# A change to a kernel

A Trainium2 kernel in Tile for eight cores. Each change is traced through the code before it is run; then its result is given, and at the end why.

## The inputs

From the reference program:

~~~python
D_MODEL = 1024
BATCH = 1
SEQ = 1024
DEPTH = 1
D_MIX = D_MODEL
D_ATTN = D_MIX // 2
D_POOL = D_MIX - D_ATTN
HEAD_DIM = 64
N_Q_HEADS = D_ATTN // HEAD_DIM
N_KV_HEADS = 2
Q_PER_KV = N_Q_HEADS // N_KV_HEADS
D_KV = N_KV_HEADS * HEAD_DIM
WINDOW = 128
BLOCK = 128
N_BUCKETS = 32
MAX_DISTANCE = 128
POOL_WINDOWS = (2, 4, 8, 16)
N_POOL_GROUPS = len(POOL_WINDOWS)
POOL_GROUP = D_POOL // N_POOL_GROUPS
D_IN = 2 * D_ATTN + 2 * D_KV + 2 * D_POOL
EPS = 1e-6
NEG = -1e30
CHUNK = 64
N_PREV_CHUNKS = 8
BAND_CHUNKS = N_PREV_CHUNKS + 1
N_HEADS = 16
D_ATTN_2 = N_HEADS * HEAD_DIM
D_CONV = D_MODEL
CONV_WIDTH = 3
MAX_REL = 256
D_FF = 4 * D_MODEL
N_BRANCHES = 2
NEG_INF = -1e30
_drawn_inputs = setup_float32
def setup_float32(seed=0):
    out = dict(first_inputs(seed))
    for name, value in second_inputs(seed + 1).items():
        if name != "x":
            out[name + "_2"] = value
    return out
def setup_float32(seed=0):
    import zlib
    import numpy as np
    out = dict(_drawn_inputs(seed))
    spreads = {}
    factors = {'attn_sink': 8.0,
     'q_norm_g_2': 8.0,
     'k_norm_g_2': 8.0,
     'rel_bias_2': 3.345,
     'conv_b_2': 7.381,
     'b_gate_2': 8.0}
    for name, (base, spread) in spreads.items():
        noise = np.random.default_rng([zlib.crc32(name.encode()), seed]).standard_normal(out[name].shape)
        drawn = base * np.exp(spread * noise) if base else spread * noise
        out[name] = __import__('jax').numpy.asarray(drawn.astype(out[name].dtype))
    for name, factor in factors.items():
        out[name] = (out[name] * factor).astype(out[name].dtype)
    return out
def setup_inputs():
    return {k: jnp.asarray(v).astype(jnp.bfloat16) for k, v in setup_float32(0).items()}
~~~

## The kernel

This version passes the check below.

~~~python
import math
import ml_dtypes
import numpy as np
import concourse.bass as bass
from concourse import mybir
from concourse.libnrt import PhysicalAddress, get_dma_mask_from_physical, logical_to_physical_core_id
BF = mybir.dt.bfloat16
F32 = mybir.dt.float32
ACT = mybir.ActivationFunctionType
ALU = mybir.AluOpType
AX = mybir.AxisListType
NEG = -1e30
EPS = 1e-6
CORES = ("core_a", "core_b", "hbm")
def input_shard_spec():
    return {
        "rel_bias_2": (CORES, None),
        "conv_w_2": (None, CORES),
        "conv_b_2": (CORES,),
        "w_up_2": (None, CORES),
        "w_down_2": (CORES, None),
    }
def _bucket(rel):
    n = np.abs(rel)
    nf = np.maximum(n, 1).astype(np.float64)
    large = 8 + np.floor(np.log(nf / 8) / math.log(16) * 8 + 1e-9).astype(np.int64)
    large = np.minimum(large, 15)
    return np.where(rel > 0, 16, 0) + np.where(n < 8, n, large)
def _onehot():
    t = np.zeros((33, 512), np.float32)
    for i in range(511):
        rel = i - 255
        if abs(rel) <= 128:
            t[int(_bucket(np.array(rel))), i] = 1.0
        else:
            t[32, i] = NEG
    return t.astype(ml_dtypes.bfloat16)
def _pool_mats():
    t = np.zeros((8, 144, 512), np.float32)
    for c in range(8):
        for g, w in enumerate((2, 4, 8, 16)):
            left = w // 2
            right = w - 1 - left
            for i in range(128):
                s = c * 128 + i
                lo, hi = max(s - left, 0), min(s + right + 1, 1024)
                for j in range(lo, hi):
                    t[c, j - c * 128 + 8, g * 128 + i] += 1.0 / (hi - lo)
                t[c, i + 8, g * 128 + i] -= 1.0
    return t.astype(ml_dtypes.bfloat16)
def _edge_mask():
    t = np.zeros((8, 128, 2), np.float32)
    t[0, :, 0] = -NEG
    t[7, :, 1] = -NEG
    return t
def _blob():
    return np.eye(128, dtype=np.float32).astype(ml_dtypes.bfloat16)
class _InOrder:
    def __init__(self, tc, eng, dep):
        self.tc, self.eng, self.dep, self.on, self.last = tc, eng, dep, False, None
    def __getattr__(self, name):
        fn = getattr(self.eng, name)
        def call(*args, **kw):
            i = fn(*args, **kw)
            if name not in ("dma_start", "partition_id") and hasattr(i, "ins"):
                if self.on and self.last is not None:
                    self.tc.add_manual_dep(i.ins, self.last, self.dep, reason="issue order")
                self.last = i.ins.name
            return i
        return call
def kernel(tc, ins, outs):
    nc = tc.nc
    issue_dep = mybir.DependencyInfo(mybir.DependencyClass.NoSync, mybir.DependencyReason.DATA)
    V, S, G, T = (_InOrder(tc, e, issue_dep) for e in (nc.vector, nc.scalar, nc.gpsimd, nc.tensor))
    SP = nc.sync
    def in_order(on):
        for e in (V, S, T):
            e.on = on
    groups = [list(range(8))]
    blob_d = nc.inline_tensor(_blob(), name="blob_c")
    oneh_d = nc.inline_tensor(_onehot(), name="oneh_c")
    emask_d = nc.inline_tensor(_edge_mask(), name="emask_c")
    cblob_d = nc.inline_tensor(_pool_mats(), name="cblob_c")
    sync_dep = mybir.DependencyInfo(mybir.DependencyClass.Sync, mybir.DependencyReason.DATA)
    def after(a, b):
        tc.add_manual_dep(a.ins, b.ins.name, sync_dep, reason="order")
    def behind(a, b):
        tc.add_manual_dep(a.ins, b.ins.name, issue_dep, reason="issue order")
        return a
    pid = SP.partition_id()
    gp = G.partition_id()
    x_in = ins["x"][0]
    w_in = ins["w_in"][0].rearrange("(k p) f -> p k f", p=128)
    w_in2 = ins["w_in_2"].rearrange("(k p) f -> p k f", p=128)
    w_gate = ins["w_gate_2"].rearrange("(k p) f -> p k f", p=128)
    from contextlib import ExitStack
    with ExitStack() as es:
        cst = es.enter_context(tc.sbuf_pool(name="cst", bufs=1))
        wp = es.enter_context(tc.sbuf_pool(name="wp", bufs=8))
        pool = {}
        def psum(name):
            if pool:
                pool["cm"].__exit__(None, None, None)
            pool["cm"] = tc.psum_pool(name=name, bufs=2, reuse_waits="tile")
            pool["ps"] = pool["cm"].__enter__()
            pool["mm"] = {"ps1": 3, "ps2": 4, "ps3": 8}[name]
        psum("ps1")
        b1cm = tc.sbuf_pool(name="b1", bufs=1)
        b1 = b1cm.__enter__()
        def mm(name="mm"):
            return pool["ps"].tile([128, 512], F32, name=name, tag="mm", bufs=pool["mm"])
        def big(name="S"):
            return pool["ps"].tile([128, 2, 512], F32, name=name, tag="S")
        def one(name="S1"):
            return pool["ps"].tile([128, 512], F32, name=name, tag="S1", bufs=4)
        uh = b1.tile([128, 512], BF, name="uh")
        V.memset(uh[:], 0.0)
        def warm(n):
            p = mm("warm")
            for _ in range(n):
                T.matmul(p[:], uh[:, 0:128], uh[:], start=True, stop=True)
        def trp(name="tr"):
            return pool["ps"].tile([128, 8, 128], BF, name=name, tag="mm", bufs=pool["mm"])
        def flat(ap):
            return ap.rearrange("p a b -> p (a b)")
        def skew(t, row, n):
            a = t[row:row + 1, :]
            return bass.AP(a.tensor, a.offset + 127, [list(a.ap[0]), [-1, 128], [1, n]])
        xb = [b1.tile([128, 1024], BF, name=f"x{j}") for j in (0, 2)]
        x_own = cst.tile([128, 1024], BF, name="x_own")
        xb.insert(1, x_own)
        blk = [(pid + 7) % 8, pid, (pid + 1) % 8]
        SP.dma_start(out=x_own[:], in_=x_in[bass.ds(pid * 128, 128), :])
        grow = b1.tile([65, 1024], BF, name="grow")
        S.dma_start(out=grow[0:1, :], in_=ins["pre_norm_g"][0:1, :])
        blob = cst.tile([128, 128], BF, name="blob")
        S.dma_start(out=blob[:], in_=blob_d[:])
        oneh = cst.tile([33, 512], BF, name="oneh")
        S.dma_start(out=oneh[:], in_=oneh_d[:])
        ident = blob[:, 0:128]
        relb = b1.tile([33, 8], BF, name="relb")
        V.memset(relb[32:33, :], 1.0)
        S.dma_start(out=relb[0:32, :], in_=ins["rel_bias"][:, :])
        G.dma_start(out=grow[32:33, :], in_=ins["post_norm_g"][0:1, :])
        G.dma_start(out=grow[64:65, :], in_=ins["norm1_g_2"].rearrange("(a f) -> a f", a=1))
        rows = b1.tile([28, 128], BF, name="rows")
        G.dma_start(out=rows[20:28, :], in_=ins["norm2_g_2"].rearrange("(k p) -> k p", p=128))
        sink = b1.tile([128, 8], BF, name="sink")
        G.dma_start(out=sink[:], in_=ins["attn_sink"][0:1, :].to_broadcast([128, 8]))
        em = b1.tile([128, 2], F32, name="em")
        G.dma_start(out=em[:], in_=emask_d[bass.ds(gp, 1), :, :].rearrange("a p c -> (a p) c"))
        for j in (0, 2):
            SP.dma_start(out=xb[j][:], in_=x_in[bass.ds(blk[j] * 128, 128), :])
        cblob = b1.tile([128, 512], BF, name="cblob")
        cblob2 = b1.tile([128, 512], BF, name="cblob2")
        V.memset(cblob2[:], 0.0)
        loads = []
        def load(out, in_, dep=None):
            d = SP.dma_start(out=out, in_=in_)
            if dep is not None:
                after(d, dep)
            elif len(loads) >= 3:
                after(d, loads[-3])
            loads.append(d)
            return d
        gTr, cTr, aTr = (cst.tile([128, 8, 128], BF, name=n) for n in ("gTr", "cTr", "aTr"))
        brow = grow[0:1, :]
        in0 = wp.tile([128, 8, 768], BF, name="in0", tag="w")
        for c in range(2):
            load(in0[:, c * 4:c * 4 + 4, 0:512], w_in[:, c * 4:c * 4 + 4, 0:512])
        load(in0[:, :, 512:768], w_in[:, :, 512:768])
        in1 = wp.tile([128, 8, 512], BF, name="in1", tag="w")
        load(in1[:, 0:4, :], w_in[:, 0:4, 1280:1792])
        in_order(True)
        ones = cst.tile([65, 128], BF, name="ones")
        V.memset(ones[:], 1.0)
        mhalf = cst.tile([128, 8], F32, name="mhalf")
        V.memset(mhalf[:], -0.5)
        actw = b1.tile([1, 1], F32, name="actw")
        S.activation(actw[:], mhalf[0:1, 0:1], ACT.Exp)
        pows = []
        def rstd_of(ss, n, d, name, pool):
            ms = pool.tile([128, n], F32, name=name + "ms")
            V.tensor_scalar(ms[:], ss, 1.0 / d, EPS, ALU.mult, ALU.add)
            r = pool.tile([128, n], F32, name=name + "r")
            pows.append(G.tensor_tensor(r[:], ms[:], mhalf[:, 0:n], ALU.pow))
            return r
        def bcast(i):
            ps_ = [one("pgb") for _ in range(2)]
            for n in range(2):
                T.matmul(ps_[n][:], ones[32 * i:32 * i + 1, :], grow[32 * i:32 * i + 1, n * 512:(n + 1) * 512], start=True, stop=True)
            return ps_
        def bcast_out(ps_, t, copy):
            for n in range(2):
                copy(t[:, n * 512:(n + 1) * 512], ps_[n][:])
            return t
        for _ in range(3):
            T.matmul(mm("warm")[:, 0:8], uh[:, 0:128], uh[:, 0:8], start=True, stop=True)
        for _ in range(3):
            T.matmul(one("warm")[:, 0:8], uh[:, 0:128], uh[:, 0:8], start=True, stop=True)
        gpre = bcast_out(bcast(0), b1.tile([128, 1024], BF, name="gpre"), lambda o, i: V.tensor_scalar(o, i, 32.0, None, ALU.mult))
        pe = mm("pe")
        T.matmul(pe[0:8, :], relb[:], oneh[:], start=True, stop=True)
        er1 = b1.tile([8, 512], BF, name="er1")
        warm(5)
        hT1 = b1.tile([128, 8, 384], BF, name="hT1")
        rr = {}
        ssb = b1.tile([128, 1], F32, name="ssb")
        for j in (1, 0, 2):
            ss = b1.tile([128, 1], F32, name=f"ss{j}")
            junk = b1.tile([128, 1024], BF, name=f"junk{j}", tag="junk")
            w = 512 if j == 1 else 1024
            S.activation(junk[:, 0:w], xb[j][:, 0:w], ACT.Square, accum_out=ss[:])
            if j == 1:
                V.tensor_tensor_reduce(out=junk[:, 512:1024], in0=x_own[:, 512:1024], in1=x_own[:, 512:1024], scale=1.0, scalar=1024 * EPS,
                                       op0=ALU.mult, op1=ALU.add, accum_out=ssb[:])
            rr[j] = ss
        hs = {}
        own_ss = b1.tile([128, 1], F32, name="own_ss")
        def r_of(j):
            if j == 1:
                ms = own_ss
                V.tensor_tensor(ms[:], rr[j][:], ssb[:], ALU.add)
            else:
                ms = b1.tile([128, 1], F32, name=f"n1{j}ms")
                V.tensor_scalar(ms[:], rr[j][:], 1024 * EPS, None, ALU.add)
            rr[j] = b1.tile([128, 1], F32, name=f"n1{j}r")
            pows.append(G.tensor_tensor(rr[j][:], ms[:], mhalf[:, 0:1], ALU.pow))
            hs[j] = b1.tile([128, 1024], BF, name=f"h{j}", tag="h", bufs=2)
        def h_of(j, n):
            h = hs[j]
            sl = slice(n * 512, n * 512 + 512)
            p = trp()
            V.scalar_tensor_tensor(out=h[:, sl], in0=xb[j][:, sl], scalar=rr[j][:, 0:1], in1=gpre[:, sl], op0=ALU.mult, op1=ALU.mult)
            for k in range(4):
                T.transpose(p[:, k, :], h[:, n * 512 + k * 128:n * 512 + (k + 1) * 128], ident)
            (V.tensor_copy if (j, n) == (2, 1) else S.copy)(hT1[:, n * 4:n * 4 + 4, j * 128:(j + 1) * 128], p[:, 0:4, :])
        qT1 = b1.tile([128, 4, 128], BF, name="qT1")
        def q_of(g, between=None):
            pq = one("pq")
            for t in range(2):
                if t == 1 and between:
                    between()
                for k in range(8):
                    T.matmul(pq[:, t * 128:(t + 1) * 128], in0[:, k, (2 * g + t) * 128:(2 * g + t + 1) * 128],
                             hT1[:, k, 128:256], start=(k == 0), stop=(k == 7))
            return pq
        def q_out(g, pq):
            pq4 = pq[:, 0:256].rearrange("p (a b) -> p a b", a=2)
            for e in range(2):
                V.tensor_scalar(qT1[64 * g:64 * g + 64, e::2, :], pq4[64 * e:64 * e + 64], -0.125, None, ALU.mult)
        r_of(1)
        V.tensor_scalar(er1[:], pe[0:8, :], -1.0, None, ALU.mult)
        T1 = b1.tile([128, 8, 384], BF, name="T1", tag="T1")
        bg_r = ins["b_gate_2"].rearrange("(a r p) -> a r p", a=2, r=8)
        rb2 = b1.tile([2, 513], BF, name="rb2")
        for c in range(2):
            for t in (2 * c, 2 * c + 1):
                for g in range(2):
                    if c == 0 or g == 0:
                        SP.dma_start(out=T1[:, t * 2 + g, :], in_=skew(er1, g * 4 + t, 384))
            if c == 0:
                load(in1[:, 4:8, :], w_in[:, 4:8, 1280:1792])
                SP.dma_start(out=rb2[:], in_=ins["rel_bias_2"][:, :])
        SP.dma_start(out=cblob[:], in_=cblob_d[bass.ds(pid, 1), 0:128, :].rearrange("a p c -> (a p) c"))
        SP.dma_start(out=cblob2[0:16, :], in_=cblob_d[bass.ds(pid, 1), 128:144, :].rearrange("a p c -> (a p) c"))
        in2 = wp.tile([128, 8, 1024], BF, name="in2", tag="w")
        for c in range(2):
            load(in2[:, c * 4:c * 4 + 4, 0:512], w_in[:, c * 4:c * 4 + 4, 768:1280])
        plw = b1.tile([128, 4, 128], BF, name="plw")
        SP.dma_start(out=plw[:], in_=ins["pool_w"][0].rearrange("g c d -> c g d"))
        for c in range(2):
            load(in2[:, c * 4:c * 4 + 4, 512:1024], w_in[:, c * 4:c * 4 + 4, 1792:2304])
        wout1 = wp.tile([128, 8, 1024], BF, name="wout1", tag="w")
        wo_r = ins["w_out"][0].rearrange("(k p) f -> p k f", p=128)
        for c in (0, 2, 4, 6):
            wout_load = load(wout1[:, c:c + 2, :], wo_r[:, c:c + 2, :])
        SP.dma_start(out=brow, in_=ins["b_gate_2"][1024:2048].rearrange("(a f) -> a f", a=1))
        w2 = wp.tile([128, 8, 7, 128], BF, name="w2", tag="w")
        seg = [0, 1024, 2048, 3072, 4096, 5120]
        for s in range(3):
            load(w2[:, :, s, :], w_in2[:, :, bass.ds(pid * 128 + seg[s], 128)])
        h_of(1, 0)
        r_of(0)
        h_of(1, 1)
        h_of(0, 0)
        pq0 = q_of(0)
        r_of(2)
        h_of(0, 1)
        def last_blocks():
            h_of(2, 0)
            h_of(2, 1)
        pq1 = q_of(1, last_blocks)
        for t in range(2, 4):
            behind(G.dma_start(out=T1[:, t * 2 + 1, :], in_=skew(er1, 4 + t, 384)), pows[-1])
        behind(G.dma_start(out=rows[0:8, :], in_=bg_r[1]), pows[-1])
        behind(G.dma_start(out=rows[8:12, :], in_=ins["pool_scale"][0].rearrange("(k p) -> k p", p=128)), pows[-1])
        behind(G.dma_start(out=rows[12:15, :], in_=ins["conv_w_2"][:, :]), pows[-1])
        behind(G.dma_start(out=rows[15:16, :], in_=ins["conv_b_2"].rearrange("(k p) -> k p", p=128)), pows[-1])
        behind(G.dma_start(out=rows[16:18, :], in_=bg_r[:, bass.ds(gp, 1), :].rearrange("a r p -> (a r) p")), pows[-1])
        for i, nm in ((18, "q_norm_g_2"), (19, "k_norm_g_2")):
            for hh in range(2):
                behind(G.dma_start(out=rows[i:i + 1, hh * 64:hh * 64 + 64], in_=ins[nm].rearrange("(k p) -> k p", k=1)), pows[-1])
        q_out(0, pq0)
        q_out(1, pq1)
        pk = mm("pk")
        for k in range(8):
            T.matmul(pk[:, 0:384], in0[:, k, 512:640], hT1[:, k, :], start=(k == 0), stop=(k == 7))
        kT1 = b1.tile([128, 384], BF, name="kT1")
        S.copy(kT1[:], pk[:, 0:384])
        pv = mm("pv")
        for j in range(3):
            for k in range(8):
                T.matmul(pv[:, j * 128:(j + 1) * 128], hT1[:, k, j * 128:(j + 1) * 128], in0[:, k, 640:768], start=(k == 0), stop=(k == 7))
        v1 = b1.tile([128, 3, 128], BF, name="v1")
        S.copy(flat(v1[:]), pv[:, 0:384])
        sinkf = b1.tile([128, 4, 2], F32, name="sinkf")
        def t1_edges(c):
            for e, o in ((0, 0), (1, 256)):
                V.tensor_scalar(T1[:, c * 4:c * 4 + 4, o:o + 128], T1[:, c * 4:c * 4 + 4, o:o + 128], em[:, e:e + 1], None, ALU.add)
        t1_edges(0)
        V.tensor_copy(sinkf[:], sink[:].rearrange("p (g t) -> p t g", g=2))
        nsink = b1.tile([128, 8], F32, name="nsink")
        V.tensor_scalar(nsink[:], flat(sinkf[:]), -1.0, None, ALU.mult)
        T2 = cst.tile([128, 2, 640], BF, name="T2")
        nm1 = b1.tile([128, 8], F32, name="nm1")
        l1 = b1.tile([128, 8], F32, name="l1")
        po1 = pool["ps"].tile([128, 512], F32, name="po1", tag="po1", bufs=1)
        b1s = {}
        def b1_scores(t):
            ss_ = [one() for _ in range(2)]
            for g in range(2):
                T.matmul(ss_[g][:, 0:384], qT1[64 * g:64 * g + 64, t, :], kT1[64 * g:64 * g + 64, :], start=True, stop=True)
            for g in range(2):
                c = t * 2 + g
                sg = ss_[g][:, 0:384]
                V.tensor_tensor_reduce(out=sg, in0=sg, in1=T1[:, c, :], scale=1.0,
                                       scalar=nsink[:, c:c + 1], op0=ALU.add, op1=ALU.min, accum_out=nm1[:, c:c + 1])
                pr = b1.tile([128, 384], BF, name="pr", tag="pr", bufs=4)
                S.activation(pr[:], sg, ACT.Exp, scale=-1.0, bias=nm1[:, c:c + 1], accum_out=l1[:, c:c + 1])
                b1s[c] = pr
        def b1_pt(t):
            pt = trp("pt")
            for g in range(2):
                for j in range(3):
                    T.transpose(pt[:, g * 3 + j, :], b1s[t * 2 + g][:, j * 128:(j + 1) * 128], ident)
            pts = b1.tile([128, 6, 128], BF, name="pts", tag="pts", bufs=2)
            (S.copy if t == 3 else V.tensor_copy)(pts[:], pt[:, 0:6, :])
            b1s["p", t] = pts
        def b1_pv(t):
            for g in range(2):
                h = g * 4 + t
                for j in range(3):
                    T.matmul(po1[:, h * 64:(h + 1) * 64], b1s["p", t][:, g * 3 + j, :], v1[:, j, g * 64:(g + 1) * 64], start=(j == 0), stop=(j == 2))
        uTs = b1.tile([128, 4, 144], BF, name="uTs")
        def pool_u(c):
            pu = mm("pu")
            for g in range(2):
                for k in range(8):
                    T.matmul(pu[:, g * 144:(g + 1) * 144], in1[:, k, (c * 2 + g) * 128:(c * 2 + g + 1) * 128], hT1[:, k, 120:264], start=(k == 0), stop=(k == 7))
            V.tensor_copy(flat(uTs[:, c * 2:c * 2 + 2, :]), pu[:, 0:288])
        u1 = b1.tile([128, 512], BF, name="u1")
        def pool_t():
            put = trp("put")
            for g in range(4):
                T.transpose(put[:, g, :], uTs[:, g, 0:128], ident)
            for g in range(4):
                T.transpose(put[0:16, 4 + g, :], uTs[:, g, 128:144], ident)
            V.tensor_copy(u1[:], flat(put[:, 0:4, :]))
            V.tensor_copy(uh[0:16, :], flat(put[0:16, 4:8, :]))
        yT1 = b1.tile([128, 4, 128], BF, name="yT1")
        def pool_y():
            py = mm("py")
            for g in range(4):
                T.matmul(py[:, g * 128:(g + 1) * 128], u1[:, g * 128:(g + 1) * 128], cblob[:, g * 128:(g + 1) * 128], start=True, stop=False)
                T.matmul(py[:, g * 128:(g + 1) * 128], uh[:, g * 128:(g + 1) * 128], cblob2[:, g * 128:(g + 1) * 128], start=False, stop=True)
            return py
        mixT = b1.tile([128, 8, 128], BF, name="mixT")
        b1_scores(0)
        b1_scores(1)
        pool_u(0)
        pool_u(1)
        b1_pt(0)
        t1_edges(1)
        b1_scores(2)
        pool_t()
        er2 = b1.tile([2, 768], BF, name="er2")
        V.tensor_scalar(er2[:, 0:384], rb2[:, 512:513].to_broadcast([2, 384]), -1.0, None, ALU.mult)
        V.tensor_scalar(er2[:, 384:768], rb2[:, 511:127:-1], -1.0, None, ALU.mult)
        b1_pv(0)
        pga = mm("pga")
        for k in range(8):
            T.matmul(pga[:], hT1[:, k, 128:256], in2[:, k, 0:512], start=(k == 0), stop=(k == 7))
        ptc = one("ptc")
        T.matmul(ptc[:, 0:28], rows[0:28, :], ident[0:28, 0:28], start=True, stop=True)
        cols = cst.tile([128, 28], F32, name="cols")
        V.tensor_copy(cols[:], ptc[:, 0:28])
        ps2 = b1.tile([128, 4], F32, name="ps2")
        V.tensor_scalar(ps2[:], cols[:, 8:12], 0.5, None, ALU.mult)
        b1_pt(1)
        sga = b1.tile([128, 512], F32, name="sga", tag="sg", bufs=2)
        S.activation(sga[:], pga[:], ACT.Tanh, scale=0.5)
        b1_scores(3)
        py = pool_y()
        b1_pv(1)
        es1 = b1.tile([128, 8], F32, name="es1")
        V.tensor_tensor(es1[:], flat(sinkf[:]), nm1[:], ALU.add)
        S.activation(es1[:], es1[:], ACT.Exp)
        V.scalar_tensor_tensor(out=sga[:], in0=sga[:], scalar=1.0, in1=pga[:], op0=ALU.add, op1=ALU.mult)
        b1_pt(2)
        pg1 = bcast(1)
        b1_pt(3)
        S.copy(flat(yT1[:]), py[:])
        V.tensor_tensor(l1[:], l1[:], es1[:], ALU.add)
        rl1 = b1.tile([128, 8], F32, name="rl1")
        V.reciprocal(rl1[:], l1[:])
        V.tensor_scalar(rl1[:], rl1[:], 0.5, None, ALU.mult)
        V.tensor_tensor(sga[:].rearrange("p (g t d) -> p g t d", g=2, t=4), sga[:].rearrange("p (g t d) -> p g t d", g=2, t=4),
                        rl1[:].rearrange("p (t g) -> p g t", g=2).unsqueeze(3).to_broadcast([128, 2, 4, 64]), ALU.mult)
        pgp = mm("pgp")
        def gate_p(t):
            for k in range(8):
                T.matmul(pgp[:, t * 128:(t + 1) * 128], in2[:, k, 512 + t * 128:512 + (t + 1) * 128], hT1[:, k, 128:256], start=(k == 0), stop=(k == 7))
        gate_p(0)
        b1_pv(2)
        gate_p(1)
        b1_pv(3)
        pg = bcast_out(pg1, b1.tile([128, 1024], BF, name="pg"), S.copy)
        a1 = b1.tile([128, 512], BF, name="a1")
        V.tensor_tensor(a1[:], po1[:], sga[:], ALU.mult)
        gate_p(2)
        pp = mm("pp")
        for g in range(4):
            T.matmul(pp[:, g * 128:(g + 1) * 128], plw[:, g, :], yT1[:, g, :], start=True, stop=True)
        pta = trp("pta")
        for t in range(4):
            T.transpose(pta[:, t, :], a1[:, t * 128:(t + 1) * 128], ident)
        V.tensor_copy(mixT[:, 0:4, :], pta[:, 0:4, :])
        gate_p(3)
        sgp = b1.tile([128, 512], F32, name="sgp", tag="sg", bufs=2)
        S.activation(sgp[:], pgp[:], ACT.Tanh, scale=0.5)
        V.scalar_tensor_tensor(out=sgp[:], in0=sgp[:], scalar=1.0, in1=pgp[:], op0=ALU.add, op1=ALU.mult)
        for g in range(4):
            V.scalar_tensor_tensor(out=mixT[:, 4 + g, :], in0=pp[:, g * 128:(g + 1) * 128], scalar=ps2[:, g:g + 1], in1=sgp[:, g * 128:(g + 1) * 128], op0=ALU.mult, op1=ALU.mult)
        pmx = [one("pmx") for _ in range(4)]
        def pm(c, k):
            T.matmul(pmx[c][:, 0:256], mixT[:, k, :], wout1[:, k, c * 256:(c + 1) * 256], start=(k == 0), stop=(k == 7))
        for k in range(4):
            for c in range(4):
                pm(c, k)
        ssm = b1.tile([128, 4], F32, name="ssm")
        junkm = b1.tile([128, 1024], BF, name="junkm", tag="junk")
        A1 = b1.tile([128, 1024], F32, name="A1", tag="T1")
        for c in range(4):
            for k in range(4, 8):
                pm(c, k)
        def m_sq(c):
            S.activation(junkm[:, c * 256:(c + 1) * 256], pmx[c][:, 0:256], ACT.Square, accum_out=ssm[:, c:c + 1])
        def m_g(c):
            sl = slice(c * 256, (c + 1) * 256)
            V.tensor_tensor(A1[:, sl], pmx[c][:, 0:256], pg[:, sl], ALU.mult)
        for c in range(4):
            m_sq(c)
            if c < 3:
                m_g(c)
        msm = b1.tile([128, 1], F32, name="msm")
        V.reduce_sum(msm[:], ssm[:], axis=AX.X)
        m_g(3)
        rm = rstd_of(msm[:], 1, 1024, "pn", b1)
        x1 = cst.tile([128, 1024], F32, name="x1")
        wgc = wp.tile([128, 8, 1024], BF, name="wgc", tag="w")
        for c in range(4):
            load(wgc[:, c * 2:c * 2 + 2, :], w_gate[:, c * 2:c * 2 + 2, 1024:2048])
        pgc = [one("pgc") for _ in range(2)]
        gn = cst.tile([128, 1024], BF, name="gn")
        for n in range(2):
            T.matmul(pgc[n][:], ones[0:1, :], brow[:, n * 512:(n + 1) * 512], start=True, stop=False)
        pg2 = bcast(2)
        warm(10)
        sxa = b1.tile([128, 1], F32, name="sxa")
        saa = b1.tile([128, 1], F32, name="saa")
        S.activation(junkm[:], A1[:], ACT.Square, accum_out=saa[:])
        junkx = b1.tile([128, 1024], BF, name="junkx", tag="h", bufs=2)
        V.tensor_tensor_reduce(out=junkx[:], in0=A1[:], in1=x_own[:], scale=2.0, scalar=0.0, op0=ALU.mult, op1=ALU.add, accum_out=sxa[:])
        w1 = b1.tile([128, 1], F32, name="w1")
        V.scalar_tensor_tensor(out=w1[:], in0=saa[:], scalar=rm[:, 0:1], in1=sxa[:], op0=ALU.mult, op1=ALU.add)
        V.scalar_tensor_tensor(out=w1[:], in0=w1[:], scalar=rm[:, 0:1], in1=own_ss[:], op0=ALU.mult, op1=ALU.add)
        V.tensor_scalar(w1[:], w1[:], 1.0 / 1024, EPS, ALU.mult, ALU.max)
        def x1_of(c):
            sl = slice(c * 256, (c + 1) * 256)
            V.scalar_tensor_tensor(out=x1[:, sl], in0=A1[:, sl], scalar=rm[:, 0:1], in1=x_own[:, sl], op0=ALU.mult, op1=ALU.add)
        for c in (2, 3):
            S.activation(x1[:, c * 256:(c + 1) * 256], A1[:, c * 256:(c + 1) * 256], ACT.Copy, scale=rm[:, 0:1])
        g1b = bcast_out(pg2, b1.tile([128, 1024], BF, name="g1b"), S.copy)
        def x1_add(c):
            sl = slice(c * 256, (c + 1) * 256)
            return G.tensor_tensor(x1[:, sl], x1[:, sl], x_own[:, sl], ALU.add)
        rx = b1.tile([128, 1], F32, name="rx")
        rx_i = G.tensor_tensor(rx[:], w1[:], mhalf[:, 0:1], ALU.pow)
        behind(x1_add(2), rx_i)
        h2 = b1.tile([128, 1024], BF, name="h2", tag="h", bufs=2)
        hTo = cst.tile([128, 4, 2, 128], BF, name="hTo")
        def gate_c(c, ks=range(2)):
            for k in ks:
                for n in range(2):
                    T.matmul(pgc[n][:], hTo[:, c, k, :], wgc[:, c * 2 + k, n * 512:(n + 1) * 512], start=False, stop=(c == 3 and k == 1))
        x1_of(0)
        x1_of(1)
        behind(x1_add(3), rx_i)
        for c in range(4):
            sl = slice(c * 256, (c + 1) * 256)
            if True:
                V.scalar_tensor_tensor(out=h2[:, sl], in0=x1[:, sl], scalar=rx[:, 0:1], in1=g1b[:, sl], op0=ALU.mult, op1=ALU.mult)
                pht = trp("pht")
                for k in range(2):
                    T.transpose(pht[:, k, :], h2[:, c * 256 + k * 128:c * 256 + (k + 1) * 128], ident)
                ho = S.copy(hTo[:, c], pht[:, 0:2, :])
            if c == 1:
                gate_c(0, (0,))
            elif c == 2:
                gate_c(0, (1,))
        for c in range(1, 4):
            gate_c(c)
        for n in range(2):
            S.activation(gn[:, n * 512:(n + 1) * 512], pgc[n][:], ACT.Tanh, scale=0.5)
        load(w2[:, :, 4, :], w_in2[:, :, bass.ds(pid * 128 + seg[4], 128)], dep=ho)
        for hh in range(2):
            after(SP.dma_start(out=T2[:, hh, :], in_=skew(er2, hh, 640)), ho)
        gqk = cst.tile([128, 1], F32, name="gqk")
        V.scalar_tensor_tensor(out=gqk[:], in0=cols[:, 18:19], scalar=-0.125, in1=cols[:, 19:20], op0=ALU.mult, op1=ALU.mult)
        bgh = cst.tile([128, 2], F32, name="bgh")
        V.tensor_scalar(bgh[:], cols[:, 16:18], 0.5, None, ALU.mult)
        dg = cst.tile([128, 3, 128], BF, name="dg")
        for j in range(3):
            V.tensor_scalar(dg[:, j, :], ident, cols[:, 12 + j:13 + j], None, ALU.mult)
        in_order(False)
        b1cm.__exit__(None, None, None)
        psum("ps2")
        ac = es.enter_context(tc.sbuf_pool(name="ac", bufs=1, reuse_waits="tile"))
        hTa = wp.tile([128, 4, 8, 2, 128], BF, name="hTa", tag="w")
        with tc.collective(replica_groups=groups, shared_outs=[hTa[:]], sems=4, stream="h") as cc:
            for n in range(4):
                inc = cc.remote_dma_broadcast_einops(hTa[:, n].rearrange("p r k f -> p r (k f)"), hTo[:, n].rearrange("p k f -> p (k f)"),
                                                     remote_sem=cc.sems[n], repeat="R p f -> S p R f")
                cc.wait_inc(cc.sems[n], inc, acquire=[hTa[:, n]])
        gTc = ac.tile([128, 8, 128], BF, name="gTc")
        qT = ac.tile([128, 8, 128], BF, name="qT")
        kT = ac.tile([128, 8, 128], BF, name="kT")
        vv = ac.tile([128, 8, 128], BF, name="vv")
        yT = ac.tile([128, 8, 128], BF, name="yT")
        kf = flat(kT[:])
        st = {}
        first = []
        def qkv_mm(b, n, ks=range(4)):
            if n == 0 and ks[0] == 0:
                st["p", b] = mm("pqkv")
            for k in ks:
                i = T.matmul(st["p", b][:, 0:384], hTa[:, n * 2 + k // 2, b, k % 2, :], w2[:, n * 4 + k, 0:3, :].rearrange("p s f -> p (s f)"),
                             start=(n == 0 and k == 0), stop=(n == 1 and k == 3))
                first.append(i)
        def qkv_out(b, first=False):
            p = st["p", b]
            raw = ac.tile([128, 256], F32, name="raw", tag="raw", bufs=3)
            S.copy(raw[:], p[:, 0:256])
            sq = ac.tile([128, 256], F32, name="sq", tag="sq", bufs=2)
            if first:
                S.activation(sq[:], raw[:], ACT.Square)
            else:
                G.tensor_tensor(sq[:], raw[:], raw[:], ALU.mult)
            S.copy(vv[:, b, :], p[:, 256:384])
            st["sq", b] = sq, ac.tile([128, 4], F32, name="sqs", tag="sqs", bufs=2)
            st["raw", b] = raw
        def qkv_rstd(b):
            sq, sqs = st["sq", b]
            V.reduce_sum(sqs[:], sq[:].rearrange("p (g d) -> p g d", d=64), axis=AX.X)
            ms = ac.tile([128, 4], F32, name="qms", tag="qms", bufs=2)
            V.tensor_scalar(ms[:], sqs[:], 1.0 / 64, EPS, ALU.mult, ALU.add)
            rq = ac.tile([128, 4], F32, name="rq", tag="rq", bufs=2)
            G.tensor_tensor(rq[:], ms[:], mhalf[:, 0:4], ALU.pow)
            st["rq", b] = rq
        def qkv_scale(b):
            raw = st["raw", b]
            rq = st["rq", b]
            qk = ac.tile([128, 256], BF, name="qk", tag="qk", bufs=3)
            V.tensor_tensor(qk[:].rearrange("p (g d) -> p g d", d=64), raw[:].rearrange("p (g d) -> p g d", d=64),
                            rq[:].unsqueeze(2).to_broadcast([128, 4, 64]), ALU.mult)
            st["qk", b] = qk
        def qk_tr(b, ob=None):
            p = trp("pqk")
            if b is not None:
                T.transpose(p[:, 1, :], st["qk", b][:, 128:256], ident)
                T.transpose(p[:, 0, :], st["qk", b][:, 0:128], ident)
            if ob is not None:
                T.transpose(p[:, 2, :], st["on", ob][:], ident)
            if b is not None:
                V.tensor_scalar(kT[:, b, :], p[:, 1, :], gqk[:, 0:1], None, ALU.mult)
                S.copy(qT[:, b, :], p[:, 0, :])
            if ob is not None:
                S.copy(yT[:, ob, :], p[:, 2, :])
        def dims(b):
            nt = min(b, 4) + 1
            return nt, nt * 128, b - nt + 1
        def scores(b, h):
            nt, n, k0 = dims(b)
            half = n // 2
            off = 640 - n
            if h == 0:
                st["l", b] = ac.tile([128, 2], F32, name="l2", tag="l2", bufs=3)
            s_ = big()
            for c in range(2):
                T.matmul(s_[:, c, 0:half], qT[64 * h:64 * h + 64, b, :], kf[64 * h:64 * h + 64, k0 * 128 + c * half:k0 * 128 + (c + 1) * half],
                         start=True, stop=True)
            m = ac.tile([128, 1], F32, name="m2", tag="m2", bufs=4)
            V.tensor_tensor_reduce(out=s_[:, :, 0:half], in0=s_[:, :, 0:half],
                                   in1=T2[:, h, off:640].rearrange("p (c f) -> p c f", c=2), scale=1.0,
                                   scalar=3e38, op0=ALU.add, op1=ALU.min, accum_out=m[:])
            st["s", b, h] = s_, m
        def soft(b, h):
            nt, n, k0 = dims(b)
            half = n // 2
            s_, m = st["s", b, h]
            pr = ac.tile([128, 640], BF, name="pr2", tag="pr2", bufs=4)
            S.activation(pr[:, 0:n].rearrange("p (c f) -> p c f", c=2), s_[:, :, 0:half], ACT.Exp, scale=-1.0, bias=m[:, 0:1], accum_out=st["l", b][:, h:h + 1])
            st["pr", b, h] = pr
        def pv_tr(b, hs=range(2)):
            nt, n, k0 = dims(b)
            for h in hs:
                pt = trp("pt2")
                for j in range(nt):
                    T.transpose(pt[:, j, :], st["pr", b, h][:, j * 128:(j + 1) * 128], ident)
                st["pt", b, h] = pt
        def pv_ev(b, h, copy=None):
            nt, n, k0 = dims(b)
            pts = ac.tile([128, 5, 128], BF, name="pts2", tag="pts2", bufs=3)
            (copy or (V.tensor_copy if h == 0 else S.copy))(pts[:, 0:nt, :], st["pt", b, h][:, 0:nt, :])
            st["pts", b, h] = pts
        def pv_mm(b):
            nt, n, k0 = dims(b)
            po = mm("po")
            for h in range(2):
                for j in range(nt):
                    T.matmul(po[:, 64 * h:64 * h + 64], st["pts", b, h][:, j, :], vv[:, k0 + j, 64 * h:64 * h + 64], start=(j == 0), stop=(j == nt - 1))
            def evac():
                rl = ac.tile([128, 2], F32, name="rl2", tag="rl2", bufs=2)
                V.reciprocal(rl[:], st["l", b][:])
                on = ac.tile([128, 128], BF, name="on", tag="on", bufs=2)
                V.tensor_tensor(on[:].rearrange("p (h d) -> p h d", h=2), po[:, 0:128].rearrange("p (h d) -> p h d", h=2),
                                rl[:].unsqueeze(2).to_broadcast([128, 2, 64]), ALU.mult)
                st["on", b] = on
            return evac
        def gemm_t(s, hf, between=None):
            p = mm("pg")
            for k in range(8):
                if k == 4 and between:
                    between()
                T.matmul(p[:].rearrange("p (r f) -> p r f", r=4), w2[:, k, s, :], hTa[:, k // 2, hf * 4:hf * 4 + 4, k % 2, :], start=(k == 0), stop=(k == 7))
            return p
        gt = ac.tile([128, 1024], BF, name="gt")
        uu = ac.tile([128, 1026], BF, name="uu")
        V.memset(uu[:, 0:2], 0.0)
        ycT = ac.tile([128, 1024], BF, name="ycT")
        def a2a(dst, src, stream):
            with tc.collective(replica_groups=groups, shared_outs=[dst], sems=1, stream=stream) as cc:
                inc = cc.remote_dma_broadcast_einops(dst, src, remote_sem=cc.sems[0], rearrange="R p S f -> S p R f")
                st["sent"] = cc.last_trigger.ins
                cc.wait_inc(cc.sems[0], inc, acquire=[dst])
        def gates(hf, between=None):
            p = gemm_t(6, hf, between)
            S.activation(gt[:, hf * 512:(hf + 1) * 512], p[:], ACT.Tanh, scale=0.5, bias=bgh[:, 0:1])
            if hf == 1:
                a2a(gTr[:], gt[:].rearrange("p (s f) -> p s f", s=8), "g")
            return None
        def conv_c(hf):
            p = gemm_t(4, hf)
            st["c", hf] = ac.tile([128, 512], F32, name="cgs", tag="cgs", bufs=2)
            S.copy(st["c", hf][:], p[:])
            return None
        def conv_x(hf):
            p = gemm_t(5, hf)
            def evac():
                V.tensor_tensor(uu[:, 2 + hf * 512:2 + (hf + 1) * 512], p[:], st["c", hf][:], ALU.mult)
            return evac
        def conv_b(hf):
            pc = mm("pc")
            for j in range(3):
                T.matmul(pc[:], dg[:, j, :], uu[:, hf * 512 + j:hf * 512 + j + 512], start=(j == 0), stop=(j == 2))
            p = gemm_t(3, hf)
            bgs = ac.tile([128, 512], F32, name="bgs", tag="cgs", bufs=2)
            S.copy(bgs[:], p[:])
            def evac():
                V.scalar_tensor_tensor(out=ycT[:, hf * 512:(hf + 1) * 512], in0=pc[:], scalar=cols[:, 15:16], in1=bgs[:], op0=ALU.add, op1=ALU.mult)
                if hf == 1:
                    a2a(cTr[:], ycT[:].rearrange("p (s f) -> p s f", s=8), "c")
            return evac
        mg = ac.tile([128, 8, 128], BF, name="mg")
        mc = ac.tile([128, 8, 128], F32, name="mc", tag="f4", bufs=2)
        ma = ac.tile([128, 8, 128], F32, name="ma", tag="f4", bufs=2)
        def conv_proj(n, ts=range(4)):
            if ts[0] == 0:
                st["pc2", n] = mm("pc2")
            pc2 = st["pc2", n]
            sl = slice(n * 4, n * 4 + 4)
            for t in ts:
                for k in range(8):
                    T.matmul(pc2[:, t * 128:(t + 1) * 128], wcp[:, k, (n * 4 + t) * 128:(n * 4 + t + 1) * 128], cTr[:, k, :], start=(k == 0), stop=(k == 7))
            def evac():
                if ts[-1] == 3:
                    V.scalar_tensor_tensor(out=flat(mc[:, sl, :]), in0=flat(gTc[:, sl, :]), scalar=1.0, in1=pc2[:], op0=ALU.add, op1=ALU.mult)
            return evac
        filler = [(conv_c, 1), (conv_x, 1), (conv_b, 0), (conv_b, 1), (gates, 0), None, None]
        for ks in ((0, 1), (2, 3)):
            for b in range(3):
                qkv_mm(b, 0, ks)
        load(w2[:, :, 5, :], w_in2[:, :, bass.ds(pid * 128 + seg[5], 128)], dep=first[0])
        load(w2[:, :, 3, :], w_in2[:, :, bass.ds(pid * 128 + seg[3], 128)], dep=first[0])
        load(w2[:, :, 6, :], w_gate[:, :, bass.ds(pid * 128, 128)])
        def load_w(name, src):
            t = wp.tile([128, 8, 1024], BF, name=name, tag="w")
            for c in range(4):
                load(t[:, c * 2:(c + 1) * 2, :], src[:, c * 2:(c + 1) * 2, :])
            return t
        wcp = load_w("wcp", ins["w_conv_proj_2"].rearrange("(k p) f -> p k f", p=128))
        wap = load_w("wap", ins["w_attn_proj_2"].rearrange("(k p) f -> p k f", p=128))
        wo2 = load_w("wo2", ins["w_out_2"].rearrange("(k p) f -> p k f", p=128))
        wud = wp.tile([128, 2, 4096], BF, name="wud", tag="w")
        wup = wud[:, 0, :].rearrange("p (k f) -> p k f", k=8)
        wdn = wud[:, 1, :].rearrange("p (k f) -> p k f", k=4)
        wup_r = ins["w_up_2"].rearrange("(k p) f -> p k f", p=128)
        for c in range(2):
            load(wup[:, c * 4:c * 4 + 4, :], wup_r[:, c * 4:c * 4 + 4, :])
        wdn_r = ins["w_down_2"].rearrange("(k p) f -> p k f", p=128)
        for c in range(2):
            load(wdn[:, c * 2:c * 2 + 2, :], wdn_r[:, c * 2:c * 2 + 2, :])
        in_order(True)
        p = trp("pgt")
        for t in range(8):
            T.transpose(p[:, t, :], gn[:, t * 128:(t + 1) * 128], ident)
        S.copy(gTc[:], p[:])
        for b in range(3):
            qkv_mm(b, 1)
            qkv_out(b, True)
            qkv_rstd(b)
        qkv_scale(0)
        conv_c(0)
        qk_tr(0)
        pend = [conv_x(0)]
        V.memset(T2[0:64, :, 576:640], -NEG)
        V.memset(T2[64:128, :, 0:64], -NEG)
        qkv_scale(1)
        qkv_scale(2)
        def flush():
            for f in pend:
                if f is not None:
                    f()
            pend.clear()
        for i in range(7):
            nxt = i + 2 if 3 <= i + 2 < 8 else None
            scores(i, 0)
            if i == 6:
                qkv_scale(7)
            soft(i, 0)
            flush()
            scores(i, 1)
            if nxt:
                qkv_mm(nxt, 0)
                qkv_mm(nxt, 1)
                qkv_out(nxt)
            soft(i, 1)
            if i >= 1:
                pv_tr(i - 1)
                if i < 6:
                    pv_ev(i - 1, 0)
                    pv_ev(i - 1, 1, V.tensor_copy if i >= 5 else None)
            if i < 6:
                qk_tr(i + 1, i - 2 if i >= 2 else None)
            else:
                def between():
                    qk_tr(7, 4)
                    pv_ev(5, 0)
                    pv_ev(5, 1, V.tensor_copy)
                gates(1, between)
            if nxt:
                qkv_rstd(nxt)
            if filler[i]:
                pend.append(filler[i][0](filler[i][1]))
            if i >= 1:
                pv_mm(i - 1)()
            if nxt and i < 5:
                qkv_scale(nxt)
        scores(7, 0)
        flush()
        scores(7, 1)
        qk_tr(None, 5)
        soft(7, 0)
        soft(7, 1)
        pv_tr(6)
        pv_ev(6, 0)
        pv_ev(6, 1, V.tensor_copy)
        conv_proj(0, (0, 1))
        pv_tr(7, (0,))
        pv_ev(7, 0)
        conv_proj(0, (2,))
        pv_tr(7, (1,))
        on6 = pv_mm(6)
        pv_ev(7, 1, V.tensor_copy)
        on6()
        merge0 = conv_proj(0, (3,))
        on7 = pv_mm(7)
        qk_tr(None, 6)
        on7()
        conv_proj(1, (0,))
        qk_tr(None, 7)
        merge0()
        conv_proj(1, (1, 2, 3))()
        in_order(False)
        a2a(aTr[:], yT[:], "a")
        psum("ps3")
        px2 = [mm("px2") for _ in range(4)]
        in_order(True)
        def px(c, k):
            T.matmul(px2[c][:, 0:256], mg[:, k, :], wo2[:, k, c * 256:(c + 1) * 256], start=(k == 0), stop=(k == 7))
        for q in range(4):
            pa2 = mm("pa2")
            for t in range(2):
                for k in range(8):
                    T.matmul(pa2[:, t * 128:(t + 1) * 128], wap[:, k, (q * 2 + t) * 128:(q * 2 + t + 1) * 128], aTr[:, k, :], start=(k == 0), stop=(k == 7))
            sl = slice(q * 2, q * 2 + 2)
            V.scalar_tensor_tensor(out=flat(ma[:, sl, :]), in0=flat(gTr[:, sl, :]), scalar=1.0, in1=pa2[:, 0:256], op0=ALU.add, op1=ALU.mult)
            V.tensor_tensor(mg[:, sl, :], ma[:, sl, :], mc[:, sl, :], ALU.add)
        x2 = ac.tile([128, 1024], F32, name="x2", tag="f4", bufs=2)
        x2b = ac.tile([128, 1024], BF, name="x2b")
        ss2 = ac.tile([128, 2], F32, name="ss2")
        hTo2 = ac.tile([128, 4, 2, 128], BF, name="hTo2")
        hTa2 = wp.tile([128, 4, 8, 2, 128], BF, name="hTa2", tag="w")
        with tc.collective(replica_groups=groups, shared_outs=[hTa2[:]], sems=4, stream="h2") as cc:
            def x2_of(c, out):
                sl = slice(c * 256, (c + 1) * 256)
                V.scalar_tensor_tensor(out=out[:, sl], in0=px2[c][:, 0:256], scalar=0.5, in1=x1[:, sl], op0=ALU.mult, op1=ALU.add)
            def send(c):
                p = trp("pxt")
                for t in range(2):
                    T.transpose(p[:, t, :], x2b[:, c * 256 + t * 128:c * 256 + (t + 1) * 128], ident)
                for t in range(2):
                    S.activation(hTo2[:, c, t], p[:, t, :], ACT.Copy, scale=cols[:, 20 + c * 2 + t:21 + c * 2 + t])
                inc = cc.remote_dma_broadcast_einops(hTa2[:, c].rearrange("p r k f -> p r (k f)"), hTo2[:, c].rearrange("p k f -> p (k f)"),
                                                     remote_sem=cc.sems[c], repeat="R p f -> S p R f")
                cc.wait_inc(cc.sems[c], inc, acquire=[hTa2[:, c]])
            def pxs(c, k0, k1):
                for k in range(k0, k1):
                    px(c, k)
            pxs(0, 0, 6)
            pxs(1, 0, 2)
            pxs(0, 6, 8)
            x2_of(0, x2b)
            pxs(1, 2, 8)
            x2_of(1, x2b)
            send(0)
            pxs(2, 0, 4)
            send(1)
            pxs(2, 4, 8)
            x2_of(2, x2b)
            pxs(3, 0, 4)
            send(2)
            pxs(3, 4, 8)
            x2_of(3, x2b)
            send(3)
            for c in range(4):
                x2_of(c, x2)
        in_order(False)
        junk2 = ac.tile([128, 1024], BF, name="junk2")
        for n in range(2):
            sl = slice(n * 512, (n + 1) * 512)
            S.activation(junk2[:, sl], x2[:, sl], ACT.Square, accum_out=ss2[:, n:n + 1])
        ss2s = ac.tile([128, 1], F32, name="ss2s")
        V.tensor_tensor(ss2s[:], ss2[:, 0:1], ss2[:, 1:2], ALU.add)
        ms2 = ac.tile([128, 1], F32, name="ms2")
        V.tensor_scalar(ms2[:], ss2s[:], 1.0 / 1024, EPS, ALU.mult, ALU.add)
        r2 = ac.tile([128, 1], F32, name="r2")
        V.reciprocal(r2[:], ms2[:])
        uT = wp.tile([128, 4, 1024], BF, name="uT", tag="w")
        parts = wp.tile([128, 8192], BF, name="parts", tag="w")
        def up(z, t, hf, c):
            for k in range(2):
                T.matmul(z.rearrange("p (r f) -> p r f", r=4), wup[:, c * 2 + k, t * 128:(t + 1) * 128], hTa2[:, c, hf * 4:hf * 4 + 4, k, :],
                         start=(c == 0 and k == 0), stop=(c == 3 and k == 1))
        def relu2(z, t, hf):
            rz = ac.tile([128, 512], F32, name="rz", tag="cgs", bufs=2)
            S.activation(rz[:], z, ACT.Relu)
            V.scalar_tensor_tensor(out=uT[:, t, hf * 512:(hf + 1) * 512], in0=z, scalar=0.0, in1=rz[:], op0=ALU.max, op1=ALU.mult)
        T.on = True
        zs = [mm("z")[:] for _ in range(4)]
        for c in range(4):
            for t in range(4):
                up(zs[t], t, 0, c)
                if c == 3:
                    relu2(zs[t], t, 0)
        for t in range(4):
            z = mm("z")[:]
            for c in range(4):
                up(z, t, 1, c)
            relu2(z, t, 1)
        T.on = False
        rcv = wp.tile([128, 8192], BF, name="rcv", tag="w")
        oa = wp.tile([128, 8192], BF, name="oa", tag="w")
        ob = ac.tile([128, 1024], BF, name="ob")
        out = outs[0][0].rearrange("(r p) f -> p r f", p=128)
        pieces = [(0, 256), (256, 256), (512, 256), (768, 192), (960, 64)]
        def queued():
            return tc.issue_after(st["sent"])
        def down(c0, w):
            part = parts[:, c0 * 8:(c0 + w) * 8].rearrange("p (s f) -> p s f", s=8)
            n = 512 // w
            for s2 in range(8 // n):
                p = mm("pd")
                for s in range(n):
                    for k in range(4):
                        T.matmul(p[:, s * w:(s + 1) * w], uT[:, k, (s2 * n + s) * 128:(s2 * n + s + 1) * 128], wdn[:, k, c0:c0 + w],
                                 start=(k == 0), stop=(k == 3))
                S.copy(flat(part[:, s2 * n:(s2 + 1) * n, :]), p[:, 0:n * w])
            with queued():
                a2a(rcv[:, c0 * 8:(c0 + w) * 8].rearrange("p (s f) -> p s f", s=8), part, f"d{c0}")
        def fin(c0, w, subs, last=False):
            for f, ws, pe in subs:
                rv = rcv[:, f * 8:(f + ws) * 8].rearrange("p (s f) -> p s f", s=8)
                fs = slice(f, f + ws)
                if pe:
                    p = mm("pf2")
                    for k in range(8):
                        T.matmul(p[:, 0:ws], ident, rv[:, k, :], start=(k == 0), stop=(k == 7))
                    red = p[:, 0:ws]
                else:
                    sm = ac.tile([128, 256], F32, name="sm", tag="sm", bufs=2)
                    V.reduce_sum(sm[:, 0:ws], rv.rearrange("p s f -> p f s"), axis=AX.X)
                    red = sm[:, 0:ws]
                V.scalar_tensor_tensor(out=ob[:, fs], in0=red, scalar=r2[:, 0:1], in1=x2[:, fs], op0=ALU.mult, op1=ALU.add)
            cs = slice(c0, c0 + w)
            o = oa[:, c0 * 8:(c0 + w) * 8].rearrange("p (s f) -> p s f", s=8)
            with queued(), tc.collective(replica_groups=groups, shared_outs=[o], sems=2, stream=f"o{c0}") as cc:
                for arm in tc.SwitchCoreId([mybir.EngineType.Pool], n=128):
                    rank = arm.logical % 8
                    root = logical_to_physical_core_id(arm.logical - rank, arm.node_id_4)
                    to = PhysicalAddress.from_phys(root, node_id=arm.node_id_4)
                    mask = get_dma_mask_from_physical(arm.pa.phys, root)
                    n_eng = bin(mask).count("1")
                    def sent(c, src):
                        c.wait_inc(c.sems[1], n_eng, acquire_for_writing=[src], block_collective=True)
                    if rank == 0:
                        inc = 0
                        for r in range(1, 8):
                            src = logical_to_physical_core_id(arm.logical + r, arm.node_id_4)
                            inc += bin(get_dma_mask_from_physical(src, root)).count("1")
                        cc.wait_entry_barrier(synchronizes=[o])
                        cc.wait_inc(cc.sems[0], inc, acquire=[o])
                        continue
                    cc.remote_dma(o[:, rank, :], ob[:, cs], remote_sem=cc.sems[0], pid=to.pnc, routing_id=to.rid, dma_engine_mask=mask,
                                  local_sem=cc.sems[1])
                    if "open" in st:
                        sent(*st["open"])
                    if last:
                        sent(cc, ob[:, cs])
                st["open"] = cc, ob[:, cs]
            st["sent"] = nc.cur_bb.bb.instructions[-1]
            with tc.If(pid == 0):
                SP.dma_start(out=out[:, 0, cs], in_=ob[:, cs])
                SP.dma_start(out=out[:, 1:8, cs], in_=o[:, 1:8, :])
        down(*pieces[0])
        down(*pieces[1])
        fin(0, 256, [(0, 256, False)])
        down(*pieces[2])
        fin(256, 256, [(256, 256, False)])
        down(*pieces[3])
        down(*pieces[4])
        fin(512, 256, [(512, 256, False)])
        fin(768, 256, [(768, 192, True), (960, 64, True)], last=True)
        pool["cm"].__exit__(None, None, None)
~~~

## The check

Each version is built for the chip and then run in the instruction-level simulator with its race detector on. The run must end, and the outputs must be finite and agree with the reference within bounds. A version can fail by a data race, a semaphore race, a deadlock, NaN or inf, wrong values, a read of memory that it has not written, or a refusal by the build. The simulator fills memory that was never written with NaN and refuses most reads of bytes that still belong to an earlier tile. Tile gives a tile its slot at its first write; tiles of one tag take their slots in the order in which the code first writes them, while other ready work may be reordered; a deadlock over slots is found when the kernel is built.

## Change 1, to the kernel above

~~~diff
--- before.py
+++ after.py
@@ -904,7 +904,7 @@
         oa = wp.tile([128, 8192], BF, name="oa", tag="w")
         ob = ac.tile([128, 1024], BF, name="ob")
         out = outs[0][0].rearrange("(r p) f -> p r f", p=128)
-        pieces = [(0, 256), (256, 256), (512, 256), (768, 192), (960, 64)]
+        pieces = [(0, 256), (256, 256), (512, 256), (768, 160), (928, 96)]
         def queued():
             return tc.issue_after(st["sent"])
         def down(c0, w):
@@ -971,5 +971,5 @@
         down(*pieces[3])
         down(*pieces[4])
         fin(512, 256, [(512, 256, False)])
-        fin(768, 256, [(768, 192, True), (960, 64, True)], last=True)
+        fin(768, 256, [(768, 160, True), (928, 96, True)], last=True)
         pool["cm"].__exit__(None, None, None)
~~~

### Trace

1. Hunk 1 changes the last two entries of `pieces` from (768, 192), (960, 64) to (768, 160), (928, 96). This touches `down`'s `w` and `c0`, the `parts` and `rcv` ranges, the columns of `wdn`, the PSUM tile `pd` and the stream names `d768`, `d928`. Hunk 2 changes the `subs` of the last `fin` to (768, 160, True), (928, 96, True). This touches reads of `rcv`, the `pf2` widths and columns of `ob`.

2. Do the new pieces still cover the columns? 256+256+256+160+96 = 1024, and 768+160 = 928, 928+96 = 1024. The `parts` ranges are [6144, 7424) and [7424, 8192), disjoint and inside 8192. The column ranges tile exactly, in `wdn[:, k, c0:c0 + w]` too.

3. The loop of `down` depends on the width through `n = 512 // w` and `for s2 in range(8 // n)`. By hand for the unchanged first piece, w = 256: n = 2, 8 // 2 = 4 trips, s2 = 0..3, blocks 0..7. All eight destination blocks of `part` are written by `S.copy(flat(part[:, s2 * n:(s2 + 1) * n, :]), p[:, 0:n * w])`.

4. The old last pieces, for reference: w = 192 gave n = 2 and four trips, 8 blocks; w = 64 gave n = 8 and one trip, 8 blocks. In both n divides 8.

5. The new fourth piece, w = 160: n = 512 // 160 = 3, and 8 // 3 = 2 trips. Trip s2 = 0 multiplies s = 0, 1, 2 into p[:, 0:480] and copies into `part[:, 0:3, :]`. Trip s2 = 1, the last, uses rows (3+s)*128 of `uT` and copies into `part[:, 3:6, :]`. Blocks 6 and 7 get neither a matmul nor a copy. In `parts` these are elements 6144 + 960 = 7104 up to 7424, bytes 14208 to 14848 of each partition.

6. The new fifth piece, w = 96: n = 512 // 96 = 5, and 8 // 5 = 1 trip. It writes `part[:, 0:5, :]` only. Blocks 5, 6, 7 are not written: elements 7424 + 480 = 7904 up to 8192.

7. Is the PSUM side legal? 3*160 = 480 and 5*96 = 480 fp32 columns, each within the 512 of one bank, which the Trainium skill's PSUM page gives as the limit of one matmul output. Each block's four matmuls run in sequence with their own `start`, and the columns are disjoint, so no group stays open across another. The narrower copy reads only p[:, 0:480], all of it written.

8. Does anything else write the missing blocks of `parts`? The tile is made by `parts = wp.tile([128, 8192], BF, name="parts", tag="w")`; there is no memset, and the other calls of `down` write [0, 2048), [2048, 4096), [4096, 6144) and, for the fifth, from 7424. Nothing else names `parts`. So elements 7104..7423 and 7904..8191 have no writer under that name.

9. Does anything read them? `a2a(rcv[...], part, f"d{c0}")` hands the whole `part` to `remote_dma_broadcast_einops` with `"R p S f -> S p R f"`: block S goes to core S. All eight blocks are sources, so blocks 6 and 7 of the fourth piece are read by a DMA on every core. This access is unconditional in the schedule.

10. What do those bytes hold? `parts` is the fourteenth tile of tag "w" in a pool of `bufs=8`, so it takes a slot that an earlier tile used. The tile `wgc` and others fill 16384 bytes per partition; even over a 14336-byte `w2` the bytes would be partly its old data, partly unwritten. Either way the send reads bytes that belong to an earlier tile or were never written.

11. Remaining places: `fin` reads `rcv[:, f * 8:(f + ws) * 8]` with the same 768/160 and 928/96 pairs, matching where `a2a` lands. `pf2` uses 160 and 96 columns, fine. The `o` range uses c0 = 768, w = 256, unchanged. The semaphore counts in `a2a` come from the returned `inc`. No ordering or wait is removed.

12. Weighing: the one fault is the truncated loop, which leaves 2 of 8 blocks and then 3 of 8 unwritten. It is met first at the send in `down(768, 160)`, on every schedule. Wrong or NaN sums on cores 5, 6 and 7 would follow only if the read were let through. The forecast is a refused read of memory that was never written or that still holds another tile's data.

Verdict before the run: it reads memory that it has not written, or goes out of bounds (chance of passing: 2 in 100).

### Result

The version read memory that it had not written, or went out of bounds.

~~~text
concourse.bass_interp.WorkerFailure: Worker process crashed during simulation: 2 (exit code 1), 3 (exit code 1), 5 (exit code 1), 6 (exit code 1), 7 (exit code 1)
Worker 2 raised RuntimeError: Attempt to read data for sbuf tensor parts_1757 (id: 255) accessed memory that's potentially conflicting with
- w2_225 (line 279, id: 46)
(The other workers' errors are in this exception's `raised`, and on stderr.)
~~~

## Trying a fix

Steps 5, 6 and 9 found this fault. The message's `parts_1757` is the tile whose last blocks no copy writes, and `w2_225` is the earlier tag "w" tile still owning bytes there. The repair must make `down` cover the remainder of 8 by `n`, for any width.

~~~diff
--- before.py
+++ after.py
@@ -911,11 +911,12 @@
             part = parts[:, c0 * 8:(c0 + w) * 8].rearrange("p (s f) -> p s f", s=8)
             n = 512 // w
-            for s2 in range(8 // n):
+            for s0 in range(0, 8, n):
+                m = min(n, 8 - s0)
                 p = mm("pd")
-                for s in range(n):
+                for s in range(m):
                     for k in range(4):
-                        T.matmul(p[:, s * w:(s + 1) * w], uT[:, k, (s2 * n + s) * 128:(s2 * n + s + 1) * 128], wdn[:, k, c0:c0 + w],
+                        T.matmul(p[:, s * w:(s + 1) * w], uT[:, k, (s0 + s) * 128:(s0 + s + 1) * 128], wdn[:, k, c0:c0 + w],
                                  start=(k == 0), stop=(k == 3))
-                S.copy(flat(part[:, s2 * n:(s2 + 1) * n, :]), p[:, 0:n * w])
+                S.copy(flat(part[:, s0:s0 + m, :]), p[:, 0:m * w])
             with queued():
                 a2a(rcv[:, c0 * 8:(c0 + w) * 8].rearrange("p (s f) -> p s f", s=8), part, f"d{c0}")
~~~

Width 160 now runs groups of 3, 3 and 2 blocks, and width 96 groups of 5 and 3, so all eight blocks of both pieces are written before the send. Each group fits one bank, at most 480 columns. Widths 256 keep their four trips. The new risk is small: one more `pd` tile for each narrow piece, over the eight rotating buffers, and block rows of 320 and 192 bytes in the sends. Chance of passing: 93 in 100.

The patched version passed the check.

The run confirms that both narrow pieces are packed whole and that the sends read written blocks; the patched version was not run on a chip. It cures the fault, adds no ordering and gives up nothing of the split 160 and 96. No other printed loop truncates a count of blocks this way.

## Why change 1 failed

The rule comes from the code: with `range(8 // n)` and `n = 512 // w`, the eight blocks are all written only if `n` divides 8. The widths 256, 192 and 64 of the passing kernel gave 2, 2 and 8, which protected the loop.

The old tile fills 8·7·128·2 = 14336 bytes, so only the fourth piece's gap, from byte 14208, reaches into it; the fifth's starts at 15808. The refused read is therefore likely the `d768` send. A chip would be harmed: `fin` sums the received blocks, so whatever bytes the slot held there would enter the outputs computed on cores 5, 6 and 7 (not run).

The trace in hindsight. The cause was reached. Steps 5 and 6 decided it, with step 9 showing that the send reads all eight blocks. One false phrase: step 7's "The narrower copy" holds only for the fifth piece (480 against 512 columns); the fourth went from 2·192 = 384 to 480, which is wider, though still within 512. Step 10 left open whose data lay in the slot, and the failing run settled it. Step 12's forecast of a refused read is borne out, and the patched version, which changes only the packing loop, passes.

To carry over. When a column split is changed in a loop that packs `n = 512 // w` blocks per trip and makes `8 // n` trips over eight blocks, check that `n` divides 8 or that the loop covers the remainder; otherwise the last blocks are sent without being written.
